# A change to a kernel

A Trainium2 kernel in raw Bass. Each change is traced through the code before it is run; then its result is given, and at the end why.

## The inputs

From the reference program:

~~~python
D_MODEL = 1024
BATCH = 1
SEQ = 1024
DEPTH = 1
MIX_DIM = D_MODEL
RWKV_HEADS = 8
RWKV_HEAD_DIM = 64
RWKV_DIM = RWKV_HEADS * RWKV_HEAD_DIM
LORA_W = 64
LORA_A = 64
LORA_G = 128
DIFF_HEADS = 4
DIFF_HEAD_DIM = 64
DIFF_DIM = DIFF_HEADS * 2 * DIFF_HEAD_DIM
RWKV_COLS = 3 * RWKV_DIM + LORA_W + LORA_A + LORA_G
DIFF_COLS = 3 * DIFF_DIM
IN_COLS = RWKV_COLS + DIFF_COLS
Q_BLOCK = 128
D_FF = 2816
CONV_WIDTH = 3
DECAY_SCALE = math.exp(-0.5)
RWKV_LN_EPS = 64e-5
NORM_EPS = 1e-6
SUBLN_EPS = 1e-5
NEG_INF = -1e30
CHUNK = 64
HEAD_DIM = 64
H_FOX = 8
H_CHK = 8
W_FOX = H_FOX * HEAD_DIM
W_CHK = H_CHK * HEAD_DIM
LEFT_CHUNKS = 8
MAX_REL = 128
N_REL = 2 * MAX_REL + 1
N_BRANCH = 2
D_FF_2 = 4 * D_MODEL
EPS = 1e-6
NEG = -1e30
N_IN = 3 * W_FOX + H_FOX + 3 * W_CHK + N_BRANCH * D_MODEL
SPLITS = tuple(np.cumsum([W_FOX, W_FOX, W_FOX, H_FOX, W_CHK, W_CHK, W_CHK]).tolist())
_drawn_inputs = setup_inputs
def setup_inputs(seed=0):
    out = dict(first_inputs(seed))
    for name, value in second_inputs(seed + 1).items():
        if name != "x":
            out[name + "_2"] = value
    return out
def setup_inputs(seed=0):
    import zlib
    import numpy as np
    out = dict(_drawn_inputs(seed))
    spreads = {}
    factors = {'k_k': 8.0,
     'ln_x_b': 5.452,
     'lambda_q1': 8.0,
     'conv_b': 3.24,
     'norm1_2': 8.0,
     'rel_bias_2': 3.632,
     'norm2_2': 4.076,
     'final_norm_2': 2.673}
    for name, (base, spread) in spreads.items():
        noise = np.random.default_rng([zlib.crc32(name.encode()), seed]).standard_normal(out[name].shape)
        drawn = base * np.exp(spread * noise) if base else spread * noise
        out[name] = __import__('jax').numpy.asarray(drawn.astype(out[name].dtype))
    for name, factor in factors.items():
        out[name] = (out[name] * factor).astype(out[name].dtype)
    return out
~~~

## The kernel

This version passes the check below. Parts that the changes do not touch are left out, as marked.

~~~python
import math
from contextlib import ExitStack
import numpy as np
import concourse.bass as bass
from concourse import mybir
F32 = mybir.dt.float32
F32R = mybir.dt.float32r
ALU = mybir.AluOpType
ACT = mybir.ActivationFunctionType
AX_X = mybir.AxisListType.X
P = 128
T = 1024
D = 1024
KT = D // P
TT = T // P
HALF = 512
# ... lines 17 to 21 left out
FF_TILES = D_FF // P
FF2_TILES = 4096 // P
IN_TILES = 26
# ... lines 25 to 61 left out
DOWN1 = FF_TILES // 2
# ... lines 63 to 66 left out
        self.sem, self.names, self.at = sem, names, 0
# ... lines 68 to 71 left out
    def done(self, instruction, name):
        assert self.names[self.at % len(self.names)] == name, (name, self.names[self.at % len(self.names)])
        self.at += 1
        instruction.then_inc(self.sem, 1)
    def wait(self, eng, name, j):
        eng.wait_ge(self.sem, j * len(self.names) + (len(self.names) + self.index[name] + 1))
# ... lines 78 to 82 left out
def build_program(nc, a, out):
    ctx = ExitStack()
    with ctx:
        base = 16512
        KB = 1024
        def at(name, offset_kb, shape, dt=F32):
            return nc.alloc_sbuf_tensor_at(name, shape, dt, offset=base + int(offset_kb * KB))
# ... lines 90 to 93 left out
        xh = at("xh", 0, [P, KT, T], F32R)
        xl = at("xl", 32, [P, KT, T], F32R)
# ... lines 96 to 101 left out
        spread_odd = at("spread_odd", 207, [P, P])
        ones = at("ones", 207.5, [P, 32])
        headones = at("headones", 206.25, [P, P])
# ... lines 105 to 110 stand in the diff
        y = at("y", 112, [P, KT, T])
        xin = at("xin", 112, [P, TT, D])
        shifted = at("shifted", 148, [P, T + 8])
# ... lines 114 to 125 left out
        dh_last = at("dh_last", 0, [P, 2, D], F32R)
        dl_last = at("dl_last", 8, [P, 2, D], F32R)
# ... lines 128 to 144 left out
        def bank2(slot):
            return ps[:, 2 * slot:2 * slot + 2, :]
        residual = dram("residual", (KT, P, T))
# ... lines 148 to 208 left out
        osb1 = [at("osb1_0", 156.25, [P, TT, P]), at("osb1_1", 200, [P, TT, P])]
        pbuf1 = at("pbuf1", 161.25, [P, 3, 2, T])
        ost1 = at("ost1", 128, [P, 2, HALF], F32R)
        ost1_lo = at("ost1_lo", 140, [P, 2, HALF], F32R)
        sq_out = at("sq_out", 102, [P, P])
        negmax1 = at("negmax1", 102.5, [P, TT, 2])
        rowsum1 = at("rowsum1", 102.625, [P, TT, 2])
        weight1 = at("weight1", 102.75, [P, TT])
        osq1 = at("osq1", 102.875, [P, TT])
        hs1 = at("hs1", 165, [P, 2, T], F32R)
        ls1 = at("ls1", 173, [P, 2, T], F32R)
        hs = at("hs", 120, [P, 2, T], F32R)
        ls = at("ls", 128, [P, 2, T], F32R)
        qs2 = at("qs2", 88, [P, 2, T], F32R)
# ... lines 223 to 244 left out
        src_ready = sem("src_ready")
        src_stored = [sem(f"src_stored{s}") for s in range(2)]
        x_hi = sem("x_hi")
        x_sq = sem("x_sq")
        x_lo = sem("x_lo")
# ... lines 250 to 259 left out
        evac_done = sem("evac_done")
# ... lines 261 to 265 left out
        def col(name, i, n=1):
            return cols[:, COL[name] + i:COL[name] + i + n]
# ... lines 268 to 284 left out
        def unit_products(pe, n, s, ready=None, first=False, x=None, before=None):
            hi, lo = x or (xh, xl)
            pe.wait_ge(w_lo, n + 1)
            if not first:
                pe.wait_ge(evac_done, n - 1)
            for kt in range(KT):
                if before is not None:
                    before(kt)
                if ready is not None:
                    pe.wait_ge(x_lo, ready + kt + 1)
# ... lines 295 to 303 left out
        def square_act(act, q, tile):
            if q >= 2:
                act.wait_ge(ss_done, q - 1)
            nc.scalar.activation(sq[:, q % 2, :], tile, ACT.Square).then_inc(x_sq, 1)
# ... lines 308 to 315 left out
        def square_sum_pe(pe, q):
            if q and q % KT == 0:
                pe.wait_ge(stat_root, q // KT)
            pe.wait_ge(x_sq, q + 1)
            quarter_sums(sq[:, q % 2, :], q % KT == 0, q % KT == KT - 1).then_inc(ss_done, 1)
        def post_sums_pe(pe, q):
# ... lines 322 to 324 left out
            pe.wait_ge(x_sq, q + KT)
            quarter_sums(sq[:, 1, :], False, True).then_inc(ss_done, 1)
        spread = bank2(3)
        def spread_pe(pe, k):
            pe.wait_ge(rstd_ready, k + 1)
            for w, half in ((spread_even, 0), (spread_odd, 1)):
                for r in range(2):
                    mm = nc.tensor.matmul(ps[:, 6 + r, half * T // 4:(half + 1) * T // 4], w[ROWS[r], :], root[ROWS[r], :],
# ... lines 333 to 337 left out
        def square_sum_dve(dve, q):
            dve.wait_ge(x_sq, q + 1)
            if q % KT == 0:
                if q:
                    dve.wait_ge(stat_root, q // KT)
                nc.vector.tensor_copy(ss[:, :], sq[:, q % 2, :]).then_inc(ss_done, 1)
            else:
# ... lines 345 to 358 stand in the diff
                square_sum_dve(dve, q)
        def apart(eng):
            eng.sem_inc(marks, 1)
        def stat_root_act(act, k):
            act.wait_ge(ss_done, KT * (k + 1))
            nc.scalar.activation(root[:, :], ps[:, STAT_BANK, 0:T // 4], ACT.Sqrt, bias=small[:, 0:1], scale=1.0 / D)\
                .then_inc(stat_root, 1)
        def stat_reciprocal(dve, k):
            dve.wait_ge(stat_root, k + 1)
            nc.vector.reciprocal(root[:, :], root[:, :]).then_inc(rstd_ready, 1)
        def paced_units(pe, n, s, r0, q0, k):
            def products(u, kt):
                t = (s + u) % 2
                return three_products(2 * t, wh[:, t, kt, :], wl[:, t, kt, :], xh[:, kt, :], xl[:, kt, :],
                                      kt == 0, kt == KT - 1)
            for kt in range(KT):
                square_sum_pe(pe, q0 + kt)
                if kt == 0:
                    pe.wait_ge(w_lo, n + 1)
                    pe.wait_ge(evac_done, n - 1)
                pe.wait_ge(x_lo, r0 + kt + 1)
                mm = products(0, kt)
                if kt == 3:
                    pe.wait_ge(w_lo, n + 2)
                    pe.wait_ge(evac_done, n)
# ... lines 384 to 431 left out
        out_act = Steps(sem("out_act"), ["square", "root", "ln0", "ln1", "hi"])
        out_dve = Steps(sem("out_dve"), ["sum", "mean", "center", "var", "rr", "norm", "gate0", "gate1"])
        out_pool = Steps(sem("out_pool"), ["lo"])
# ... lines 435 to 443 left out
        def prepare_pe(pe, j, what):
            mm = nc.tensor.matmul
            if what == "lora0" or what == "lora1":
# ... lines 447 to 457 left out
                elif h == 1:
# ... lines 459 to 467 left out
        def scores_of_block(pe, j, b):
            if b == 0:
# ... lines 470 to 477 stand in the diff
                    t = slice(b * P + r * CHUNK, b * P + (r + 1) * CHUNK)
                    ins = tile64(ps[ROWS[r], 4 * hh + 2 * g, i * P:(i + 1) * P], bt[ROWS[hh], t],
# ... lines 480 to 784 left out
        def ln_act(act, j):
            for h in range(2):
                out_pe.wait(act, f"tY{h}", j)
                out_act.done(fn_act(y_mix[:, h * HALF:(h + 1) * HALF], ps[:, out_bank(j) + 4 * h, :], ACT.Identity,
                                    bias=col("ln_x_b", j), scale=col("ln_x_w", j)), f"ln{h}")
# ... lines 790 to 849 left out
        def prepare_dve(dve, j, what):
            tt, stt = nc.vector.tensor_tensor, nc.vector.scalar_tensor_tensor
            done = pre_dve.done
            k = rkv_of(j, 1)
            if what == "sum":
                pre_act.wait(dve, "w1", j)
                pre_act.wait(dve, "Pi", j - 1)
                pre_sum.done(nc.vector.tensor_tensor_scan(css[:, :], chunk_mask[:, :], sg[:, :], 0.0, ALU.mult, ALU.add), "css")
                pre_sum.wait(dve, "css", j)
                pre_sum.done(tt(sg[:, :], css[:, :], sg[:, :], ALU.subtract), "cp")
            elif what == "clamp":
                pre_root.wait(dve, "r1", j)
                done(nc.vector.tensor_scalar(kb[:, :], kb[:, :], 1e-12, None, ALU.max), "clamp")
                pre_dve.wait(dve, "clamp", j)
            elif what[:2] == "rc":
                part = kb[:, int(what[2]) * (T // 4):(int(what[2]) + 1) * (T // 4)]
                done(nc.vector.reciprocal(part, part), what)
            elif what == "keys":
                pre_dve.wait(dve, "rc3", j)
                pre_norm.wait(dve, "n1", j)
                done(stt(out=kk[:, :], in0=k, scalar=col("k_k", j), in1=kb[:, :], op0=ALU.mult, op1=ALU.mult), "kk")
                pre_dve.wait(dve, "kk", j)
                pre_act.wait(dve, "a1", j)
                done(tt(kb[:, :], kk[:, :], iclr[:, :], ALU.mult), "kb")
            elif what == "mixed":
                pre_dve.wait(dve, "kb", j)
                done(nc.vector.tensor_scalar(iclr[:, :], iclr[:, :], 1.0, col("k_a", j), ALU.subtract, ALU.mult), "ka")
                pre_dve.wait(dve, "ka", j)
                done(stt(out=k, in0=iclr[:, :], scalar=1.0, in1=k, op0=ALU.add, op1=ALU.mult), "km")
            elif what == "decayed":
                pre_act.wait(dve, "Pp", j)
                rw_pe.wait(dve, "SK1", j - 1)
                rw_dve.wait(dve, "G1", j - 1)
                done(stt(out=ar[:, :, 0, :], in0=blocks(kk[:, :]), scalar=-1.0, in1=blocks(sg[:, :]), op0=ALU.mult,
                         op1=ALU.mult), "A")
                done(tt(ar[:, :, 1, :], blocks(rkv_of(j, 0)), blocks(dec[:, :]), ALU.mult), "R")
                pre_pool.wait(dve, "Kh", j - 1)
                done(tt(bt[:, :], kb[:, :], dec_inv[:, :], ALU.mult), "Bt")
            else:
                pre_dve.wait(dve, "km", j)
                done(tt(ktl[:, :], k, dec_inv[:, :], ALU.mult), "Kt")
                rw_pool.wait(dve, "pcI", j - 1)
                done(nc.vector.tensor_copy(pc[:, 0:T // CHUNK], dec[:, CHUNK - 1:T:CHUNK]), "pc")
        def scores_dve(dve, j):
            tt = nc.vector.tensor_tensor
# ... lines 895 to 928 left out
        def gate_dve(dve, j):
            for h in range(2):
                out_pe.wait(dve, f"gate{h}", j)
                out_act.wait(dve, f"ln{h}", j)
                part = slice(h * HALF, (h + 1) * HALF)
                out_dve.done(nc.vector.tensor_tensor(y_mix[:, part], ps[:, out_bank(j) + 4 * h, :], y_mix[:, part], ALU.mult),
                             f"gate{h}")
        def center_dve(dve, j):
            tt = nc.vector.tensor_tensor
# ... lines 938 to 957 left out
        def rwkv_dve(dve, j):
            tt = nc.vector.tensor_tensor
# ... lines 960 to 1013 left out
        def key_ends_pool(pool, j):
            tt = nc.gpsimd.tensor_tensor
# ... lines 1016 to 1021 left out
        def prepare_pool(pool, j):
            tt = nc.gpsimd.tensor_tensor
# ... lines 1024 to 1033 left out
        def rwkv_pool(pool, j):
            tt = nc.gpsimd.tensor_tensor
# ... lines 1036 to 1084 left out
        def d1_names():
            pe, act, dve = ["tv00", "s00", "tv01", "s01"], ["vt00", "vt01", "ex000", "ex001"], ["sl0", "mx000", "mx001"]
            for b in range(HEADS1 + 1):
                if b < HEADS1:
                    act.append(f"sc{b}0")
                    dve += [f"rl{b}0", f"w{b}0"]
                if b:
                    dve.append(f"os{b - 1}7")
# ... lines 1093 to 1099 stand in the diff
                dve += [f"mx{b}1{m}" for m in range(2)] + [f"pb{b}0"]
                for n in range(TT):
                    more = n + 2 < TT
                    if more:
# ... lines 1104 to 1110 stand in the diff
                        dve += [f"mx{b}{n + 2}{m}" for m in range(2)]
                    pe += [f"t{b}{n}{g}" for g in groups1(n)]
                    act.append(f"pt{b}{n}0")
# ... lines 1114 to 1119 left out
                        dve.append(f"os{b}{n - 1}")
                    if n in (2, 3) and b:
                        dve.append(f"lo{b - 1}{n - 2}")
# ... lines 1123 to 1128 stand in the diff
                        act.append(f"sq{b}{n - 1}")
                    if n == TT - 1 and b + 1 < HEADS1:
                        pe += [f"tv{b + 1}0", f"s{b + 1}0", f"tv{b + 1}1"]
# ... lines 1132 to 1137 left out
        d1_pe, d1_act, d1_dve = (Steps(sem(name), names)
                                 for name, names in zip(("d1_pe", "d1_act", "d1_dve"), d1_names()))
# ... lines 1140 to 1152 left out
        def stage1_free(eng, u):
            if u == 0:
                eng.wait_ge(src_stored[1], 16 * 4)
# ... lines 1156 to 1159 left out
        def d1_program_pe(pe):
# ... lines 1161 to 1163 left out
            def fill(count):
                for _ in range(count):
# ... lines 1166 to 1168 left out
                    kt, part, h = k // 6, k % 6 // 2, k % 2
                    if k == 0:
                        pe.wait_ge(w_lo, n + 1)
                        pe.wait_ge(evac_done, n if u < 12 else n - 1)
# ... lines 1173 to 1179 left out
            def bank_free(use):
                for steps, name in turned[0]:
                    steps.wait(pe, name, 0)
                turned[0] = use
            def scores(b, n):
                if n == 0:
                    pe.wait_ge(d1_loaded, 160 * (b + 1))
                if n:
                    d1_dve.wait(pe, f"mx{b}{n - 1}1", 0)
                elif b:
                    d1_dve.wait(pe, f"mx{b - 1}{TT - 1}1", 0)
# ... lines 1191 to 1200 left out
            def turn_values(b, h):
                bank_free([(d1_act, f"vt{b}{h}")])
# ... lines 1203 to 1206 left out
            def turn(b, n, g):
                d1_dve.wait(pe, f"pb{b}{n}", 0)
                bank_free([(d1_dve if g else d1_act, f"pt{b}{n}{g}")])
                for k in range(4 * g, min(4 * g + 4, n + 1)):
                    ins = nc.tensor.transpose(ps[:, 4, (k - 4 * g) * P:(k - 4 * g + 1) * P],
# ... lines 1212 to 1218 stand in the diff
                d1_pe.done(ins, f"to{b}{h}")
            def output(b, n):
                d1_act.wait(pe, f"pt{b}{n}0", 0)
                if n >= 4:
                    d1_dve.wait(pe, f"pt{b}{n}1", 0)
                d1_act.wait(pe, f"vt{b}1", 0)
                if n:
                    d1_dve.wait(pe, f"os{b}{n - 1}", 0)
                elif b:
                    d1_dve.wait(pe, f"os{b - 1}{TT - 1}", 0)
# ... lines 1229 to 1235 left out
            pe.wait_ge(evac_done, FIRST1)
# ... lines 1237 to 1265 left out
            d1_dve.wait(pe, f"os{b}{TT - 1}", 0)
# ... lines 1267 to 1273 left out
        def d1_program_act(act):
            fn = nc.scalar.activation
            def values(b):
                for h in range(2):
# ... lines 1278 to 1280 left out
                    d1_act.done(fn(vt1[b % 2][:, 4 * h:4 * h + 4, :], ps[:, 4, :], ACT.Copy), f"vt{b}{h}")
            def exps(b, n):
                size = (n + 1) * P
                for m in range(2):
                    d1_dve.wait(act, f"mx{b}{n}{m}", 0)
                    part = pbuf1[:, (TT * b + n) % 3, m, 0:size]
                    d1_act.done(fn(part, part, ACT.Exp, scale=-1.0, bias=negmax1[:, n, m:m + 1],
                                   accum_out=rowsum1[:, n, m:m + 1]), f"ex{b}{n}{m}")
            def scale(b, n):
                part = pbuf1[:, (TT * b + n) % 3, 0, 0:(n + 1) * P]
                d1_dve.wait(act, f"rl{b}{n}", 0)
                d1_act.done(fn(part, part, ACT.Copy, scale=rowsum1[:, n, 0:1]), f"sc{b}{n}")
            def square(b, n):
                d1_dve.wait(act, f"os{b}{n}", 0)
                if n or b:
                    d1_act.wait(act, f"sq{b}{n - 1}" if n else f"sq{b - 1}{TT - 1}", 0)
                d1_act.done(fn(sq_out[:, :], osb1[b % 2][:, n, :], ACT.Square, accum_out=osq1[:, n:n + 1]), f"sq{b}{n}")
            def root(b):
                d1_act.wait(act, f"sq{b}{TT - 1}", 0)
                d1_act.done(fn(osq1[:, :], osq1[:, :], ACT.Sqrt, bias=small[:, 3:4], scale=1.0 / P), f"root{b}")
            def output(b, h):
                d1_pe.wait(act, f"to{b}{h}", 0)
                act.wait_ge(parked1_stored, 32 * b)
                d1_act.done(fn(ost1[:, h, :], ps[:, 4, :], ACT.Copy, scale=small[:, 4:5]), f"ot{b}{h}")
            def store(b):
                d1_act.wait(act, f"ot{b}1", 0)
                act.dma_start(parked1[b, 0], ost1[:, :, :].bitcast(F32).rearrange("p h n -> p (h n)"))\
                    .then_inc(parked1_stored, 16)
                d1_dve.wait(act, f"lo{b}1", 0)
# ... lines 1310 to 1313 left out
            for b in range(HEADS1):
                scale(b, 0)
# ... lines 1316 to 1360 left out
        def d1_program_dve(dve):
            tt, stt = nc.vector.tensor_tensor, nc.vector.scalar_tensor_tensor
            shifts = []
            def slope(b):
                if b:
                    d1_dve.wait(dve, f"mx{b - 1}{TT - 1}1", 0)
# ... lines 1367 to 1369 left out
            def maxima(b, n):
# ... lines 1371 to 1373 left out
                if step >= 3:
                    ob, on = divmod(step - 3, TT)
                    d1_pe.wait(dve, f"t{ob}{on}{on // 4}", 0)
                d1_dve.wait(dve, f"sl{b}", 0)
# ... lines 1378 to 1382 left out
            def inverse(b, n):
                d1_act.wait(dve, f"ex{b}{n}1", 0)
                d1_dve.done(nc.vector.reciprocal(rowsum1[:, n, :], rowsum1[:, n, :]), f"rl{b}{n}")
                d1_dve.wait(dve, f"rl{b}{n}", 0)
                d1_dve.done(tt(weight1[:, n:n + 1], rowsum1[:, n, 1:2], small[:, 2:3], ALU.mult), f"w{b}{n}")
            def combine(b, n):
                d1_act.wait(dve, f"sc{b}{n}", 0)
                d1_dve.wait(dve, f"w{b}{n}", 0)
                p = pbuf1[:, (TT * b + n) % 3, :, 0:(n + 1) * P]
                d1_dve.done(stt(out=p[:, 0, :], in0=p[:, 1, :], scalar=weight1[:, n:n + 1], in1=p[:, 0, :],
                                op0=ALU.mult, op1=ALU.add), f"pb{b}{n}")
            def output(b, n):
                d1_pe.wait(dve, f"o{b}{n}", 0)
                d1_dve.done(nc.vector.tensor_copy(osb1[b % 2][:, n, :], ps[:, 5, n % 4 * P:n % 4 * P + P]), f"os{b}{n}")
            def normed(b):
# ... lines 1398 to 1406 stand in the diff
                                in1=ost1[:, h, :].bitcast(F32), op0=ALU.mult, op1=ALU.subtract), f"lo{b}{h}")
            def evac(u):
# ... lines 1409 to 1411 left out
                elif u == 12:
                    d1_pe.wait(dve, f"o{HEADS1 - 1}{TT - 1}", 0)
                elif u:
                    dve.wait_ge(stage_ready, u)
                nc.vector.tensor_tensor(shifted_of(u), bank2(fill_slot(u)), rstd[:, :], ALU.mult)\
                    .then_inc(evac_done, 1)
# ... lines 1418 to 1420 left out
            def shift(count=None):
                for u in shifts[:count]:
                    tile = ORDER1[FIRST1 + u]
                    dve.wait_ge(evac_done, FIRST1 + u + 1)
# ... lines 1425 to 1437 left out
                    stt(out=stage1[:, u % 2, :], in0=diff_t[:, :], scalar=col("mu_shift", tile),
# ... lines 1439 to 1445 left out
            for b in range(HEADS1):
                inverse(b, 0)
                if b:
                    output(b - 1, TT - 1)
# ... lines 1450 to 1457 stand in the diff
                        maxima(b, n + 2)
                    if n >= 4:
# ... lines 1460 to 1462 left out
                        d1_dve.done(nc.vector.tensor_copy(pt1[:, n % 2, HALF:HALF + size], ps[:, 4, 0:size]), f"pt{b}{n}1")
                    if n:
                        output(b, n - 1)
                    if n in (2, 3) and b:
# ... lines 1467 to 1472 stand in the diff
                    if n == TT - 1 and b + 1 < HEADS1:
                        slope(b + 1)
# ... lines 1475 to 1478 left out
            normed(b)
# ... lines 1480 to 1483 left out
            for what in ("clamp", "rc0", "rc1", "rc2", "rc3", "sum"):
                prepare_dve(dve, 0, what)
# ... lines 1486 to 1493 stand in the diff
        def d1_loads(sp, b):
            if b:
# ... lines 1496 to 1659 left out
        def a2_program_pe(pe):
# ... lines 1661 to 1663 left out
            def fill(count):
                for _ in range(count):
# ... lines 1666 to 1668 left out
                    kt, part, h = k // 6, k % 6 // 2, k % 2
# ... lines 1670 to 1722 left out
            def outputs(b, pair):
# ... lines 1724 to 1731 left out
                for kb in range(old[0], new[-1] + 1):
                    lo = 0 if kb in old else P
                    hi = 2 * P if kb in new else P
# ... lines 1735 to 1771 left out
        def a2_program_act(act):
            fn = nc.scalar.activation
# ... lines 1774 to 1779 left out
            def exps(b, n):
                size = P * len(keys_of(b, n))
                for m in range(2):
                    a2_dve.wait(act, f"mx{b}{n}{m}", 0)
                    part = pbuf[:, (TT * b + n) % 3, m, 0:size]
                    a2_act.done(fn(part, part, ACT.Exp, scale=-1.0, bias=negmax2[:, n, m:m + 1],
                                   accum_out=rowsum2[:, n, m:m + 1]), f"ex{b}{n}{m}")
# ... lines 1787 to 1794 left out
            def store(b, h):
                part = slice(h * HALF, (h + 1) * HALF)
# ... lines 1797 to 1839 left out
        def a2_program_dve(dve):
            def maxima(b, n):
# ... lines 1842 to 1844 left out
                if step >= 3:
                    ob, on = divmod(step - 3, TT)
# ... lines 1847 to 1866 left out
            def low(b, h):
                a2_act.wait(dve, f"ot{b}{h}", 0)
                if b < PAIRS - 1:
                    dve.wait_ge(parked_stored[h], 32 * b)
                    lo, hi = ost_lo[:, h, :], ost[:, h, :]
                else:
                    part = slice(h * HALF, (h + 1) * HALF)
                    lo, hi = xl[:, b, part], xh[:, b, part]
# ... lines 1875 to 1887 left out
            for b in range(PAIRS):
                maxima(b, 1)
                for n in range(TT):
# ... lines 1891 to 1894 left out
                    for m in range(2):
                        part = pbuf[:, (TT * b + n) % 3, m, 0:size]
# ... lines 1897 to 1971 left out
        down_added = sem("down_added")
# ... lines 1973 to 2001 left out
        def post_add(dve, k, kt, gain, r0, q0):
# ... lines 2003 to 2005 left out
            dve.wait_ge(x_lo, r0 + kt - 1)
            dve.wait_ge(x_sq, q0 + kt - 1)
            dve.wait_ge(src_stored[s], 16 * ((r0 + kt) // 2))
# ... lines 2009 to 2018 left out
        def post_norm_act(act, k, r0, q0, pre_gain):
            for kt in range(KT):
                prep_act(act, r0 + kt, q0 + kt, pre_gain, (added, KT * k + kt + 1))
                act.dma_start(residual[kt], src[:, kt % 2, :]).then_inc(src_stored[kt % 2], 16)
        def post_norm_loads(sp, k):
            for s in range(2):
                sp.wait_ge(src_stored[s], 16 * 4 * (k + 1))
            for kt in range(KT):
                if kt >= 2:
                    sp.wait_ge(added, KT * k + kt - 1)
                sp.dma_start(hres[:, kt % 2, :], residual[kt]).then_inc(h_loaded[kt % 2], 16)
# ... lines 2030 to 2041 left out
        def split_last_hi(act, d, units):
            act.wait_ge(d_loaded, 16 * d + 16)
            act.wait_ge(mm_done, units)
            nc.scalar.activation(dh_last[:, :, :], draw[:, :, :], ACT.Copy).then_inc(d_hi, 1)
        def split_last_lo(pool, d):
# ... lines 2047 to 2070 stand in the diff
                                        lo[:, kt, :], kt == 0, kt == 1)
                mm.then_inc(down_done, 1)
        def turn_residual(pe, kt):
# ... lines 2074 to 2077 left out
            elif kt == 1:
# ... lines 2079 to 2090 left out
        def last_down_add(dve, d):
            dve.wait_ge(gain_loaded, 16)
            for m in range(TT + 1):
                if m < TT:
                    dve.wait_ge(down_done, KT * d + m + 2)
                    nc.vector.tensor_tensor(y[:, m, :], bank2(2 + m % 2), y[:, m, :], ALU.add).then_inc(down_added, 1)
                if m:
                    t = m - 1
                    dve.wait_ge(out_root, m)
                    nc.vector.reciprocal(token_rstd[:, t:t + 1], token_ss[:, t:t + 1]).then_inc(out_rstd, 1)
# ... lines 2101 to 2104 left out
        def token_roots_act(act, d):
            for m in range(TT):
                act.wait_ge(down_added, KT * d + m + 2)
# ... lines 2108 to 2110 left out
                nc.scalar.activation(token_ss[:, m:m + 1], token_ss[:, m:m + 1], ACT.Sqrt, bias=small[:, 0:1],
                                     scale=1.0 / D).then_inc(out_root, 1)
        def add_one(dve, d, m):
            dve.wait_ge(down_done, KT * d + m + 2)
            nc.vector.tensor_tensor(y[:, m, :], bank2(2 + m % 2), y[:, m, :], ALU.add).then_inc(down_added, 1)
# ... lines 2116 to 2121 left out
        def y_squares_act(act, d, q0):
            for m in range(KT):
                act.wait_ge(down_added, KT * d + m + 2)
                square_act(act, q0 + m, y[:, m, :])
        ff1_act = Steps(sem("ff1_act"), [f"{x}{t}" for t in range(2) for x in ("cg", "cv", "ge", "h")])
        ff1_dve = Steps(sem("ff1_dve"), [f"{x}{t}" for t in range(2) for x in ("ag", "bg", "av", "bv", "m", "l")])
        ff2_act = Steps(sem("ff2_act"), [f"h{t}" for t in range(2)])
        ff2_dve = Steps(sem("ff2_dve"), [f"{x}{t}" for t in range(2) for x in ("r", "l")])
        def ff1_dve_chunk(dve, c, par, d=None, last=None):
# ... lines 2131 to 2173 left out
        def ff1_act_chunk(act, c, par, last=False, begun=False):
            for t in range(2):
                if t and not last:
                    split_down_hi(act, c)
                for r, x in enumerate("gv"):
# ... lines 2179 to 2189 left out
                    ff1_act.done(nc.scalar.activation(cb[:, r, :], ub[:, r, 2:T + 2], ACT.Identity,
                                                      scale=col_at("conv_w", 2 * 2 * FF_TILES + tile),
                                                      bias=col_at("conv_b", tile)), f"c{x}{t}")
# ... lines 2193 to 2200 left out
        def ff2_dve_chunk(dve, c, par, d=None, last=None):
# ... lines 2202 to 2225 left out
        def ff2_act_chunk(act, c, par, last=False, first=False):
            for t in range(2):
# ... lines 2228 to 2234 left out
                ff2_dve.wait(act, f"r{t}", c)
                act.wait_ge(down_done, KT * (DOWN1 - 1 + c) + 1)
# ... lines 2237 to 2243 left out
        def _(sp):
# ... lines 2245 to 2267 left out
            def lora_weights(j):
                pre_pe.wait(sp, "i1", j - 1)
                sp.dma_start(lora_w[0:64, :], a["w_decay_up"][:, j * P:(j + 1) * P]).then_inc(lora_w_ready, 16)
                sp.dma_start(lora_w[64:128, :], a["w_iclr_up"][:, j * P:(j + 1) * P]).then_inc(lora_w_ready, 16)
# ... lines 2272 to 2278 left out
                out_pe.wait(sp, "gate1", j - 1)
                sp.dma_start(gate_w[:, :], a["w_gate_up"][:, j * P:(j + 1) * P]).then_inc(gate_w_ready, 16)
# ... lines 2281 to 2291 stand in the diff
            gate_weights(RWKV_TILES - 1)
            d1_reload(sp)
# ... lines 2294 to 2299 left out
            with sp.Fori(0, DOWN1 - 1) as c:
# ... lines 2301 to 2304 left out
            c = DOWN1 - 1
# ... lines 2306 to 2310 left out
            sp.wait_ge(down_done, KT * DOWN1 + 1)
            post_norm_loads(sp, 1)
            sp.wait_ge(x_lo, 17)
            sp.dma_start(small[0:FOX_HEADS, 5:6], a["forget_bias"]).then_inc(fa_loaded, 16)
# ... lines 2315 to 2376 left out
            gain = a["final_gain"]
# ... lines 2378 to 2390 left out
        def _(pool):
# ... lines 2392 to 2454 left out
            pool.wait_ge(x_lo, 16)
# ... lines 2456 to 2466 left out
            pool.wait_ge(x_lo, 24)
# ... lines 2468 to 2495 left out
            split_last_lo(pool, DOWN1 + DOWN2 - 1)
        @block.scalar
        def _(act):
            for steps in (pre_act, pre_root, sc_act, rw_act, out_act, d1_act, a2_act, ff1_act,
                          ff2_act):
                steps.start(act)
            act.wait_ge(cols_ready, 16)
            nc.scalar.activation(small[:, 4:5], col("diff_subln", 0), ACT.Copy, scale=1.0 - LAM_INIT)\
# ... lines 2504 to 2507 left out
            for kt in range(KT):
                s = kt % 2
# ... lines 2510 to 2516 stand in the diff
                s = u % 2
                split_hi(act, u + 2, s)
                act.wait_ge(evac_done, u + 1)
# ... lines 2520 to 2533 left out
            for kt in range(KT):
# ... lines 2535 to 2538 left out
                nc.scalar.activation(y[:, kt, :], bank2(n % 2), ACT.Copy).then_inc(evac_done, 1)
                act.wait_ge(evac_done, n + 1)
# ... lines 2541 to 2563 left out
            nc.scalar.activation(fa_abs[:, :], fa_abs[:, :], ACT.Exp, scale=-1.0).then_inc(fa_act, 1)
            act.wait_ge(fa_act, 2)
            nc.scalar.activation(fa_abs[:, :], fa_abs[:, :], ACT.Ln, bias=ones[0:FOX_HEADS, 0:1]).then_inc(fa_act, 1)
# ... lines 2567 to 2569 left out
            for u in range(QKV2):
                k = u % 2
                split_hi(act, U_QKV2 + 2 + u, (U_QKV2 + k) % 2)
                act.wait_ge(evac_done, U_QKV2 + 1 + u)
# ... lines 2574 to 2606 left out
        def _(pe):
# ... lines 2608 to 2615 left out
            for kt in range(KT + 2):
                if kt < KT:
                    if kt % 4 == 0:
                        pe.wait_ge(x_loaded[kt // 4], 16 * TT // 2)
                    if kt >= 2:
                        pe.wait_ge(src_ready, kt - 1)
# ... lines 2622 to 2626 left out
                if k >= 0:
# ... lines 2628 to 2630 left out
                    pe.wait_ge(x_lo, k + 1)
                    mm = three_products(0, wh[:, 0, k, :], wl[:, 0, k, :], xh[:, k, :], xl[:, k, :], k == 0, k == KT - 1)
            mm.then_inc(mm_done, 1)
            pe.wait_ge(src_ready, KT)
# ... lines 2635 to 2652 left out
            def up_chunk(c, h):
                for k in range(4):
                    if k == 2:
                        down_products(pe, ff1_dve, c - 1, c - 1, h)
                    unit_products(pe, U_UP + 4 * c + k, k % 2)
            with pe.Fori(0, DOWN1 // 2 - 1) as i:
                for h in range(2):
                    up_chunk(2 * i + 1 + h, h)
            up_chunk(DOWN1 - 2, 0)
# ... lines 2662 to 2668 stand in the diff
            unit_products(pe, U_QKV2 + 1, U_FA % 2)
            with pe.Fori(1, QKV2 // 2) as i:
                for k in range(2):
                    unit_products(pe, U_QKV2 + 2 * i + k, (U_QKV2 + k) % 2)
            a2_program_pe(pe)
            for m in range(KT):
# ... lines 2675 to 2677 left out
                pe.wait_ge(evac_done, n - 1 if m else n)
                for kt in range(KT):
                    if m == 0 and kt < PAIRS - 1:
                        pe.wait_ge(park_loaded[kt], 32)
                    elif m == 0:
                        a2_dve.wait(pe, f"xl{PAIRS - 1}1", 0)
# ... lines 2684 to 2700 left out
            token_products(pe, ff2_dve, 0, DOWN1, 0)
            unit_products(pe, U_UP2 + 3, (U_UP2 + 3) % 2)
            def chunk(c, h):
                for k in range(2):
                    if k:
                        token_products(pe, ff2_dve, c - 1, DOWN1 - 1 + c, h)
# ... lines 2707 to 2709 left out
                for h in range(2):
                    chunk(2 * i + 1 + h, h)
            c = DOWN2 - 1
# ... lines 2713 to 2719 stand in the diff
                          ff2_dve):
                steps.start(dve)
            dve.sem_inc(down_added, 1)
# ... lines 2723 to 2740 left out
            nc.vector.tensor_copy(small[:, 2:3], ps[:, 4, 0:1]).then_inc(lam_dve, 1)
            dve.wait_ge(cols_ready, 16)
            for kt in range(KT + 1):
# ... lines 2744 to 2758 stand in the diff
                stage1_free(dve, u)
                if u < 4:
                    nc.vector.scalar_tensor_tensor(out=stage1[:, k, :], in0=bank2(k), scalar=0.125, in1=rstd[:, :],
                                                   op0=ALU.mult, op1=ALU.mult).then_inc(evac_done, 1)
                else:
                    nc.vector.tensor_tensor(stage1[:, k, :], bank2(k), rstd[:, :], ALU.mult).then_inc(evac_done, 1)
# ... lines 2765 to 2773 left out
            for s in range(2):
                dve.wait_ge(src_stored[s], 16 * 8)
# ... lines 2776 to 2791 left out
            for s in range(2):
                dve.wait_ge(src_stored[s], 16 * 12)
            nc.vector.tensor_tensor(fa[:, :], ps[0:FOX_HEADS, 0:2, :].rearrange("p a n -> p (a n)"),
                                    rstd[0:FOX_HEADS, :], ALU.mult).then_inc(evac_done, 1)
            dve.wait_ge(fa_loaded, 16)
            dve.wait_ge(evac_done, U_FA + 1)
            nc.vector.tensor_scalar(fa[:, :], fa[:, :], small[0:FOX_HEADS, 5:6], None, ALU.add).then_inc(fa_dve, 1)
# ... lines 2799 to 2807 left out
            for u in range(QKV2):
# ... lines 2809 to 2811 left out
                if u % 12 < 4:
                    nc.vector.scalar_tensor_tensor(out=stage[:, k, :], in0=bank2(n % 2), scalar=0.125, in1=rstd[:, :],
                                                   op0=ALU.mult, op1=ALU.mult).then_inc(evac_done, 1)
                else:
                    nc.vector.tensor_tensor(stage[:, k, :], bank2(n % 2), rstd[:, :], ALU.mult)\
                        .then_inc(evac_done, 1)
# ... lines 2818 to 2882 left out
~~~

## The check

Each version is built for the chip and then run in the instruction-level simulator with its race detector on. The run must end, and the outputs must be finite and agree with the reference within bounds. A version can fail by a data race, a semaphore race, a deadlock, NaN or inf, wrong values, a read of memory that it has not written, or a refusal by the build. The simulator fills memory that was never written with NaN and refuses most reads of bytes that still belong to an earlier tile.

## Change 1, to the kernel above

~~~diff
--- before.py
+++ after.py
@@ -105,6 +105,7 @@
         small = at("small", 206.75, [P, 64])
         rstd = at("rstd", 144, [P, T])
         src = at("src", 184, [P, 2, T])
+        src_first = [src[:, 0, :], src[:, 1, :], at("src2", 157, [P, T])[:, :], at("src3", 161, [P, T])[:, :]]
         sq = at("sq", 192, [P, 2, T])
         ss = at("ss", 200, [P, T])
         root = at("root", 200, [P, T // 4])
@@ -345,14 +346,14 @@
                 dve.wait_ge(ss_done, q)
                 nc.vector.tensor_tensor(ss[:, :], ss[:, :], sq[:, q % 2, :], ALU.add).then_inc(ss_done, 1)
         def prep_act(act, r, q, gain, ready):
-            kt, s = r % KT, r % 2
+            kt, tile = r % KT, src_first[r % 4] if r < KT else src[:, r % 2, :]
             act.wait_ge(ready[0], ready[1])
-            nc.scalar.activation(xh[:, kt, :], src[:, s, :], ACT.Identity, scale=col(gain, kt)).then_inc(x_hi, 1)
-            square_act(act, q, src[:, s, :])
+            nc.scalar.activation(xh[:, kt, :], tile, ACT.Identity, scale=col(gain, kt)).then_inc(x_hi, 1)
+            square_act(act, q, tile)
         def prep_dve(dve, r, q, gain, sums=False):
-            kt, s = r % KT, r % 2
+            kt, tile = r % KT, src_first[r % 4] if r < KT else src[:, r % 2, :]
             dve.wait_ge(x_hi, r + 1)
-            nc.vector.scalar_tensor_tensor(out=xl[:, kt, :], in0=src[:, s, :], scalar=col(gain, kt),
+            nc.vector.scalar_tensor_tensor(out=xl[:, kt, :], in0=tile, scalar=col(gain, kt),
                                            in1=xh[:, kt, :].bitcast(F32), op0=ALU.mult, op1=ALU.subtract)\
                 .then_inc(x_lo, 1)
             if sums:
@@ -470,8 +471,8 @@
                 pre_dve.wait(pe, "Bt", j)
                 if j:
                     rw_dve.wait(pe, "G1", j - 1)
-                else:
-                    pe.wait_ge(evac_done, IN_TILES)
+            elif b == 4 and j == 0:
+                pe.wait_ge(evac_done, IN_TILES)
             g, i = b // 4, b % 4
             for hh in range(2):
                 for r in range(2):
@@ -1093,7 +1094,7 @@
                     act.append(f"sq{b - 1}7")
                 if b == HEADS1:
                     act += [f"root{b - 1}", f"ot{b - 1}0", f"ot{b - 1}1"]
-                    dve += [f"rr{b - 1}"] + [f"on{b - 1}{i}" for i in range(TT)] + [f"lo{b - 1}0", f"lo{b - 1}1"]
+                    dve += [f"rr{b - 1}", f"on{b - 1}", f"lo{b - 1}0", f"lo{b - 1}1"]
                     pe += [f"to{b - 1}0", f"to{b - 1}1"]
                     break
                 act += [f"ex{b}1{m}" for m in range(2)]
@@ -1104,7 +1105,6 @@
                         pe.append(f"s{b}{n + 2}")
                     if n == 1 and b:
                         act.append(f"root{b - 1}")
-                        dve += [f"rr{b - 1}"] + [f"on{b - 1}{i}" for i in range(TT)]
                     if n + 1 < TT:
                         dve += [f"rl{b}{n + 1}", f"w{b}{n + 1}"]
                     if more:
@@ -1123,6 +1123,8 @@
                     if n + 1 < TT:
                         act.append(f"sc{b}{n + 1}")
                         dve.append(f"pb{b}{n + 1}")
+                    if n == 1 and b:
+                        dve += [f"rr{b - 1}", f"on{b - 1}"]
                     if more:
                         act += [f"ex{b}{n + 2}{m}" for m in range(2)]
                     if n:
@@ -1212,7 +1214,7 @@
                                               pbuf1[:, (TT * b + n) % 3, 0, k * P:(k + 1) * P], ident[:, :])
                 d1_pe.done(ins, f"t{b}{n}{g}")
             def turn_output(b, h):
-                d1_dve.wait(pe, f"on{b}{TT - 1}", 0)
+                d1_dve.wait(pe, f"on{b}", 0)
                 bank_free([(d1_act, f"ot{b}{h}"), (d1_dve, f"lo{b}{h}")])
                 for i in range(4):
                     ins = nc.tensor.transpose(ps[:, 4, i * P:(i + 1) * P], osb1[b % 2][:, 4 * h + i, :], ident[:, :])
@@ -1398,9 +1400,8 @@
                 d1_act.wait(dve, f"root{b}", 0)
                 d1_dve.done(nc.vector.reciprocal(osq1[:, :], osq1[:, :]), f"rr{b}")
                 d1_dve.wait(dve, f"rr{b}", 0)
-                for i in range(TT):
-                    part = osb1[b % 2][:, i, :]
-                    d1_dve.done(nc.vector.tensor_scalar(part, part, osq1[:, i:i + 1], None, ALU.mult), f"on{b}{i}")
+                part = osb1[b % 2][:, :, :]
+                d1_dve.done(tt(part, part, osq1[:, :].unsqueeze(2).broadcast_to([P, TT, P]), ALU.mult), f"on{b}")
             def low(b, h):
                 d1_act.wait(dve, f"ot{b}{h}", 0)
                 d1_dve.done(stt(out=ost1_lo[:, h, :], in0=ps[:, 4, :], scalar=small[:, 4:5],
@@ -1450,8 +1451,6 @@
                 maxima(b, 1)
                 combine(b, 0)
                 for n in range(TT):
-                    if n == 1 and b:
-                        normed(b - 1)
                     if n + 1 < TT:
                         inverse(b, n + 1)
                     if n + 2 < TT:
@@ -1467,6 +1466,8 @@
                         low(b - 1, n - 2)
                     if n + 1 < TT:
                         combine(b, n + 1)
+                    if n == 1 and b:
+                        normed(b - 1)
                     shift()
                     for u in ENDS1.get((b, n), ()):
                         evac(u)
@@ -1486,8 +1487,8 @@
             evac(12)
             prepare_dve(dve, 0, "keys")
             prepare_dve(dve, 0, "mixed")
+            prepare_dve(dve, 0, "decayed")
             evac(13)
-            prepare_dve(dve, 0, "decayed")
             scores_dve(dve, 0)
             strict_scores_dve(dve, 0)
             shift()
@@ -2047,24 +2048,27 @@
             pool.wait_ge(d_hi, d + 1)
             nc.gpsimd.tensor_tensor(dl_last[:, :, :], draw[:, :, :], dh_last[:, :, :].bitcast(F32), ALU.subtract)\
                 .then_inc(d_lo, 1)
-        def down_products(pe, steps, c, d, par, hi=None, lo=None):
+        def down_bank_free(pe, d, m, behind):
+            if m > 1:
+                pe.wait_ge(down_added, KT * d + m)
+            else:
+                pe.wait_ge(down_added, KT * d + (m if behind else 1))
+        def down_products(pe, steps, c, d, par, hi=None, lo=None, behind=False):
             hi, lo = hi or dh, lo or dl
             pe.wait_ge(d_lo, d + 2)
             steps.wait(pe, "l1", c)
             for m in range(KT):
-                if m != 1:
-                    pe.wait_ge(down_added, KT * d + max(m - 1, 0) + 1)
+                down_bank_free(pe, d, m, behind)
                 for kt in range(2):
                     mm = three_products(4 + 2 * (m % 2), hi[:, kt, m * P:(m + 1) * P], lo[:, kt, m * P:(m + 1) * P],
                                         fh[:, par, kt, :], fl[:, par, kt, :], kt == 0, kt == 1)
                 mm.then_inc(down_done, 1)
-        def token_products(pe, steps, c, d, par, hi=None, lo=None):
+        def token_products(pe, steps, c, d, par, hi=None, lo=None, behind=False):
             hi, lo = hi or dh, lo or dl
             pe.wait_ge(d_lo, d + 2)
             steps.wait(pe, "l1", c)
             for m in range(TT):
-                if m != 1:
-                    pe.wait_ge(down_added, KT * d + max(m - 1, 0) + 1)
+                down_bank_free(pe, d, m, behind)
                 t = slice(m * P, (m + 1) * P)
                 for kt in range(2):
                     mm = three_products(4 + 2 * (m % 2), fh[:, par, kt, t], fl[:, par, kt, t], hi[:, kt, :],
@@ -2281,11 +2285,13 @@
             lora_weights(0)
             gate_weights(0)
             d1_program_sp(sp)
+            lora_weights(1)
             for s in range(2):
                 sp.wait_ge(stage_stored[s], STAGES1)
             sp.wait_ge(mm_done, IN_TILES)
             for j in range(1, RWKV_TILES):
-                lora_weights(j)
+                if j >= 2:
+                    lora_weights(j)
                 rwkv_loads(j)
                 if j >= 2:
                     gate_weights(j - 1)
@@ -2510,7 +2516,7 @@
                 if kt == 4:
                     split_hi(act, 1, 1, first=True)
                 prep_act(act, kt, kt, "ln_attn_pre", (src_ready, kt + 1))
-                act.dma_start(residual[kt], src[:, s, :]).then_inc(src_stored[s], 16)
+                act.dma_start(residual[kt], src_first[kt % 4]).then_inc(src_stored[s], 16)
             stat_root_act(act, 0)
             rstd_copy_act(act, 0)
             for u in range(FIRST1):
@@ -2662,7 +2668,7 @@
             for k in range(4):
                 unit_products(pe, U_UP + 4 * (DOWN1 - 1) + k, k % 2)
             down_products(pe, ff1_dve, DOWN1 - 2, DOWN1 - 2, 1)
-            down_products(pe, ff1_dve, DOWN1 - 1, DOWN1 - 1, 0, dh_last, dl_last)
+            down_products(pe, ff1_dve, DOWN1 - 1, DOWN1 - 1, 0, dh_last, dl_last, behind=True)
             post_sums_pe(pe, 24)
             spread_pe(pe, 3)
             paced_units(pe, U_FA, 0, 16, 32, 4)
@@ -2713,7 +2719,7 @@
             for k in range(2):
                 unit_products(pe, U_UP2 + 2 * c + k, (U_UP2 + k) % 2)
             token_products(pe, ff2_dve, c - 1, DOWN1 - 1 + c, (c - 1) % 2)
-            token_products(pe, ff2_dve, c, DOWN1 + c, c % 2, dh_last, dl_last)
+            token_products(pe, ff2_dve, c, DOWN1 + c, c % 2, dh_last, dl_last, behind=True)
         @block.vector
         def _(dve):
             for steps in (pre_dve, pre_sum, sc_dve, rw_dve, out_dve, d1_dve, a2_dve, ff1_dve,
@@ -2744,15 +2750,17 @@
                 s = kt % 2
                 if kt < KT:
                     dve.wait_ge(xt_done, kt + 1)
-                    if kt >= 2:
-                        dve.wait_ge(x_lo, kt - 1)
-                        dve.wait_ge(x_sq, kt - 1)
-                        dve.wait_ge(src_stored[s], 16 * (kt // 2))
-                    nc.vector.tensor_copy(src[:, s, :], bank2(1 + 2 * s)).then_inc(src_ready, 1)
+                    if kt >= 4:
+                        dve.wait_ge(x_lo, kt - 3)
+                        dve.wait_ge(x_sq, kt - 3)
+                        dve.wait_ge(src_stored[s], 16 * (kt // 2 - 1))
+                    nc.vector.tensor_copy(src_first[kt % 4], bank2(1 + 2 * s)).then_inc(src_ready, 1)
                 if kt:
                     prep_dve(dve, kt - 1, kt - 1, "ln_attn_pre")
             stat_reciprocal(dve, 0)
             dve.wait_ge(rstd_copied, 1)
+            for s in range(2):
+                dve.wait_ge(src_stored[s], 16 * 4)
             for u in range(FIRST1):
                 k = u % 2
                 dve.wait_ge(mm_done, u + 1)
~~~

### Trace

1. The hunks in order.
 - `src_first`: two new 4 KiB tiles at 157 and 161 KB join the two halves of `src`.
 - `prep_act` and `prep_dve` read through `src_first` when r < KT.
 - `scores_of_block`: the wait `evac_done >= IN_TILES` moves from b == 0 to b == 4 for j == 0.
 - `d1_names`, three edits: the eight `on{b}{i}` become one `on{b}`, and `rr{b-1}`, `on{b-1}` move from the start of trip n == 1 to after `pb{b}{n+1}`.
 - `turn_output` waits on `on{b}`.
 - `normed`: one broadcast multiply over `osb1[b % 2]` and `osq1`.
 - DVE loop: `normed(b - 1)` moves behind `combine(b, n + 1)`.
 - "decayed" goes before `evac(13)`.
 - `down_bank_free` and `behind` change waits on `down_added` for slots 2 and 3.
 - SP: `lora_weights(1)` moves earlier.
 - ACT stores and the DVE prologue use `src_first`; waits on `src_stored` become four deep, and two waits for 64 are added.

2. Does the four-deep rotation free a tile soon enough? At kt = 4, tile 0 is rewritten. DVE waits `x_lo >= 1`, `x_sq >= 1` and `src_stored[0] >= 16*(2-1) = 16`, the store of kt = 0. At kt = 5, `src_stored[1] >= 16` covers kt = 1. At kt = 7, it waits for 4, 4 and `src_stored[1] >= 32`, the stores of 1 and 3. `x_hi` is covered through `x_lo`. One store is in flight against two per semaphore: kt = 0 and kt = 2 both post to `src_stored[0]`. The value 16 could be filled partly by kt = 2's engines. The DMA page of the Trainium skill warns of this: with two DMAs in flight on one semaphore, a threshold can pass before the first has fully landed. In the old code kt = 2 was written only after `src_stored[0] >= 16`, so only one was in flight. In the new code kt = 2 is written to its own tile with no wait, and ACT issues its store after `src_ready >= 3`. So both stores can be in flight when DVE waits for 16 at kt = 4. This is a real suspicion: the wait can be met by mixed increments. Whether the checker reports it depends on how it models increments of two DMAs from one queue, which the code does not settle.

3. PSUM side of the prologue: `bank2(1 + 2 * s)` is written again after PE waits `src_ready >= kt - 1`. The copy out increments `src_ready` as before, so the banks hold. At the end, the new waits for 64 mean all four stores per semaphore are over before the first evacuation. Tiles at 157 to 165 KB also meet `osb1_0` (156.25 to 160.25) and `pbuf1` (from 161.25), which are first used in attention, behind those waits. Other residents of 157 to 165 KB are in left-out lines.

4. `behind`: `down_added` starts at 1, so after tile m of product d it is KT*d + m + 2. For m = 0, slot 2 was last used by tile 6 of d - 1, giving 1 + KT*(d-1) + 7 = KT*d, exactly the new threshold. For m = 1, slot 3 and tile 7 give KT*d + 1, again exact. For m = 2, tile 0 of d gives KT*d + 2, equal to KT*d + m. Without `behind`, m = 0 waits KT*d + 1 as before. These close.

5. Scores: b < 4 gives g = 0 and banks 0 and 4; b = 4 gives g = 1 and banks 2 and 6, where the wait now stands. The slot of unit 13 comes from `fill_slot`, left out. DVE still runs `evac(13)` before `scores_dve`, and "decayed" precedes it, so PE's wait for `Bt` does not need the evacuation. No cycle shows.

6. Step counts for `d1_dve`: the program at trip n = 1 does `rl{b}2`, `w{b}2`, `mx{b}3*`, `os{b}0`, `pb{b}2`, `rr{b-1}`, `on{b-1}`. The list has the same order. In the tail, `rr`, `on`, `lo0`, `lo1` match. The assertion in `done` holds.

7. The multiply: `part` is [P, 8, 128], and `osq1[:, :].unsqueeze(2).broadcast_to([P, TT, P])` has the same shape. Both are F32 in SBUF starting at partition 0, legal for VectorE. It follows `d1_dve.wait(dve, f"rr{b}", 0)`, so the reciprocal has landed.

8. `osq1` is a single [P, 8] tile shared by all heads. Who writes it next after `normed(b - 1)`? On ACT, `square(b, 0)` has `accum_out=osq1[:, 0:1]`. The list places `sq{b}{n - 1}` under `if n`, so `sq{b}0` is in trip n = 1. Its waits are `d1_dve.wait(act, f"os{b}{n}", 0)`, here `os{b}0`, and `sq{b-1}7` on ACT.

9. What did `os{b}0` promise? `Steps.wait` waits for the index of the name, hence for all names ahead of it. Formerly `rr{b-1}` and all `on{b-1}{i}` stood ahead of `os{b}0`, so the square came after the reads of `osq1`. Now, for b = 1, the order is `os10`, `pb12`, `rr0`, `on0`. The threshold for `os10` is at least three increments below that of `on0`.

10. Could another ACT wait in trip n = 1 supply the order? Listed ACT entries there: `root{b-1}`, `pt{b}10`, `sc{b}2` (waits `rl{b}2`), `ex{b}3m` (waits `mx{b}3m`), then `sq{b}0`. Each DVE name waited for stands before `rr{b-1}`. PE's `to{b-1}0` waits for `on{b-1}`, but `ot{b-1}0` must precede `lo{b-1}0` of trip 2; nothing in `square` waits for it. Even if left-out lines placed `ot` elsewhere, the printed `square` carries no such wait, and `turn_output` in trip 1 ahead of it is not suggested.

11. So while DVE does `combine(1, 2)`, the reciprocal of `osq1` and the multiply, ACT may write `osq1[:, 0:1]` from head 1. That is a write against DVE's in-place read and write, unordered. If the square wins, head 0's column 0 is also scaled wrongly, and DVE's reciprocal can corrupt head 1's sum.

12. SP: `lora_weights(1)` waits for `i1` of j = 0, which PE issues in preparing j = 0; no return wait is visible.

13. Ranking: the `osq1` conflict arises for each head b >= 1 on every schedule, as no edge exists, and is a data race. The shared `src_stored` threshold of step 2 is earlier but depends on how the checker treats DMAs of one queue. Wrong values would be reported only behind these. The forecast is a data race on `osq1`.

Verdict before the run: it fails with a data race (chance of passing: 7 in 100).

### Result

The version failed with a semaphore race.

~~~text
SemaphoreRace: DVE (I-18050) waits for semaphore $107 src_stored0 >= 16, which can be met by Activation (I-1483) (incremented it to 16) and also by Activation (I-1492) (incremented it to 32): on hardware the wait may pass after either.
~~~

## Trying a fix

Step 2 found this: DVE I-18050 is the kt = 4 wait for 16; ACT I-1483 and I-1492 store kt = 0 and kt = 2 on `src_stored0`. ACT must await each store's predecessor on its semaphore. Steps 9 to 11's `osq1` conflict is separate: `square` needs `on{b - 1}`.

~~~diff
--- before.py
+++ after.py
@@ -1297,4 +1297,6 @@
                 if n or b:
                     d1_act.wait(act, f"sq{b}{n - 1}" if n else f"sq{b - 1}{TT - 1}", 0)
+                if b and n == 0:
+                    d1_dve.wait(act, f"on{b - 1}", 0)
                 d1_act.done(fn(sq_out[:, :], osb1[b % 2][:, n, :], ACT.Square, accum_out=osq1[:, n:n + 1]), f"sq{b}{n}")
             def root(b):
@@ -2517,4 +2519,6 @@
                     split_hi(act, 1, 1, first=True)
                 prep_act(act, kt, kt, "ln_attn_pre", (src_ready, kt + 1))
+                if kt >= 2:
+                    act.wait_ge(src_stored[s], 16 * (kt // 2))
                 act.dma_start(residual[kt], src_first[kt % 4]).then_inc(src_stored[s], 16)
             stat_root_act(act, 0)
~~~

Each store is now issued after the earlier stores on its semaphore have landed, so DVE's thresholds of 16 and 32 are unambiguous on both semaphores, with all four tiles kept. For head b >= 1, `square(b, 0)` waits for `on{b - 1}`; DVE reaches it after `pb{b}2`, whose `sc{b}2` stands ahead of `sq{b}0` on ACT, so no cycle shows. Step counts stay. Left-out residents of 157 to 165 KB, the slot of unit 13 and PE's place for `turn_output` remain risks. Chance of passing: 77 in 100.

The patched version passed the check.

The run confirms that the two added waits pass the check together. It does not prove the `osq1` wait, which no run tested alone, and the patched version was not run on a chip. The `src_stored` wait cures the reported fault. It gives up overlap between successive stores on one semaphore; four semaphores, one for each tile, with the later waits recounted, would keep it (not run). The `osq1` wait holds back the next head's first square; two `osq1` tiles, alternating like `osb1`, would avoid that.

## Why change 1 failed

When a wait counts one DMA's increment, another DMA's increment of the same semaphore that it does not count is safe only if it is ordered after the wait, or after the increments that the wait counted. The Trainium skill's DMA page gives the reason: each engine posts its own increment. Before the change, DVE's wait for `16 * (kt // 2)` ahead of filling kt = 2 gave that order, and ACT inherited it through `src_ready`. After the change, the store of kt = 2 is ordered neither after DVE's wait for 16 nor after the increments of the store of kt = 0.

On a chip DVE could overwrite tile 0 while its store still reads it, so the saved residual could be wrong (not run).

The trace in hindsight. Step 2 found the cause, but left the verdict open: "Whether the checker reports it depends on how it models increments of two DMAs from one queue, which the code does not settle." The skill page it cited settles the hardware side: completion is not FIFO per issuing engine, so the shared queue does not hold the second store's first increments behind the first store's last ones, and the threshold is ambiguous. The same step's statements that 16 at kt = 5 "covers kt = 1" and that 32 at kt = 7 stands for the stores of 1 and 3 are false for the same reason: the next store on `src_stored[1]` may already be in flight and fill part of the count.

Step 13 then ranked this below `osq1`, although it stands in the prologue, ahead of all attention work, and was equally unordered.

Steps 8, 9 and 11 describe the race on `osq1` as far as the printed code shows it. Step 10 is wrong that the place of `ot{b - 1}0` would not matter: if it stood ahead of `sq{b}0` on ACT, its wait for `to{b - 1}0`, which follows `on{b - 1}`, would supply the order. That place is in left-out lines, and the race was not reported, so no run confirms it. The patched version does not have it, because `square(b, 0)` now waits for `on{b - 1}`. In the kernel before the change, `rr` and all the `on` names stood ahead of `os{b}0`.

To carry over. When a buffer rotation is deepened but its DMA semaphores are not, check, for each wait, that every DMA it does not count is still issued either after that wait or after the DMAs it counts have completed. The old buffer-free wait may have been the only thing ordering them.
